# A change to a kernel

A Trainium2 kernel in Tile. Each change is traced through the code before it is run; then its result is given, and at the end why.

## The inputs

From the reference program:

~~~python
D_MODEL = 2048
BATCH = 1
SEQ = 256
DEPTH = 1
MEM_LEN = 256
CHUNK = 64
RET_HEADS = 4
RET_DK = 256
RET_DV = 256
GLA_HEADS = 4
GLA_DK = 128
GLA_DV = 256
GLA_LOWRANK = 16
GLA_TAU = 16.0
MIX_WIDTH = RET_HEADS * RET_DV + GLA_HEADS * GLA_DV
ROPE_BASE = 10000.0
MEM_HEADS = 4
MEM_HEAD_DIM = D_MODEL // MEM_HEADS
N_GROUPS = 4
EXPERTS_PER_GROUP = 8
N_EXPERTS = N_GROUPS * EXPERTS_PER_GROUP
EXPERT_FF = 512
FINE_TOP_K = 2
MOE_BLOCK = 128
LN_EPS = 1e-5
DEEPNORM_ALPHA = (2 * DEPTH) ** 0.25
DEEPNORM_BETA = (8 * DEPTH) ** -0.25
IN_SIZES = (RET_HEADS * RET_DK, RET_HEADS * RET_DK, RET_HEADS * RET_DV, RET_HEADS * RET_DV,
            GLA_HEADS * GLA_DK, GLA_HEADS * GLA_DK, GLA_HEADS * GLA_DV, GLA_HEADS * GLA_DV,
            GLA_LOWRANK)
IN_WIDTH = sum(IN_SIZES)
kernel_name = "hymba_retnet_gla_hmoe_deepnorm"
_drawn_inputs = setup_inputs
def setup_inputs(seed: int = 0) -> dict:
    key = jax.random.key(seed)
    ks = jax.random.split(key, 26)
    nrm = jax.random.normal
    L, D = DEPTH, D_MODEL
    offset = jax.random.randint(ks[2], (BATCH, 1), 0, 1024, dtype=jnp.int32)
    positions = offset + jnp.arange(SEQ, dtype=jnp.int32)[None, :]
    return {
        "x": nrm(ks[0], (BATCH, SEQ, D), jnp.float32),
        "mem": nrm(ks[1], (BATCH, MEM_LEN, D), jnp.float32),
        "positions": positions,
        "w_in": nrm(ks[3], (L, D, IN_WIDTH)) * D ** -0.5,
        "w_gla_a2": nrm(ks[4], (L, GLA_LOWRANK, GLA_HEADS * GLA_DK)) * GLA_LOWRANK ** -0.5,
        "b_gla_a": 0.1 * nrm(ks[5], (L, GLA_HEADS * GLA_DK)),
        "g_gla_norm": 1.0 + 0.02 * nrm(ks[6], (L, GLA_DV)),
        "w_mix_out": nrm(ks[7], (L, MIX_WIDTH, D)) * MIX_WIDTH ** -0.5 * DEEPNORM_BETA,
        "ln1_g": 1.0 + 0.02 * nrm(ks[8], (L, D)),
        "ln1_b": 0.02 * nrm(ks[9], (L, D)),
        "w_mq": nrm(ks[10], (L, D, D)) * D ** -0.5,
        "w_mk": nrm(ks[11], (L, D, D)) * D ** -0.5,
        "w_mv": nrm(ks[12], (L, D, D)) * D ** -0.5,
        "w_mo": nrm(ks[13], (L, D, D)) * D ** -0.5 * DEEPNORM_BETA,
        "ln2_g": 1.0 + 0.02 * nrm(ks[14], (L, D)),
        "ln2_b": 0.02 * nrm(ks[15], (L, D)),
        "w_route_group": nrm(ks[16], (L, D, N_GROUPS)) * D ** -0.5,
        "b_route_group": 0.01 * nrm(ks[17], (L, N_GROUPS)),
        "w_route_expert": nrm(ks[18], (L, D, N_EXPERTS)) * D ** -0.5,
        "b_route_expert": 0.01 * nrm(ks[19], (L, N_GROUPS, EXPERTS_PER_GROUP)),
        "w_exp_gate": nrm(ks[20], (L, N_EXPERTS, D, EXPERT_FF)) * D ** -0.5,
        "w_exp_up": nrm(ks[21], (L, N_EXPERTS, D, EXPERT_FF)) * D ** -0.5,
        "w_exp_down": nrm(ks[22], (L, N_EXPERTS, EXPERT_FF, D)) * EXPERT_FF ** -0.5 * DEEPNORM_BETA,
        "ln3_g": 1.0 + 0.02 * nrm(ks[23], (L, D)),
        "ln3_b": 0.02 * nrm(ks[24], (L, D)),
    }
def setup_inputs(seed=0):
    import zlib
    import numpy as np
    out = dict(_drawn_inputs(seed))
    spreads = {}
    factors = {'b_gla_a': 4.42,
     'g_gla_norm': 8.0,
     'b_route_group': 26.7,
     'b_route_expert': 13.577,
     'ln3_g': 8.314,
     'ln3_b': 8.186}
    for name, (base, spread) in spreads.items():
        noise = np.random.default_rng([zlib.crc32(name.encode()), seed]).standard_normal(out[name].shape)
        drawn = base * np.exp(spread * noise) if base else spread * noise
        out[name] = __import__('jax').numpy.asarray(drawn.astype(out[name].dtype))
    for name, factor in factors.items():
        out[name] = (out[name] * factor).astype(out[name].dtype)
    return out
~~~

## The kernel

This version passes the check below.

~~~python
import math
from contextlib import ExitStack
import numpy as np
import concourse.bass as bass
import concourse.tile as tile
from concourse import mybir
from concourse._compat import with_exitstack
F32 = mybir.dt.float32
F32R = mybir.dt.float32r
I32 = mybir.dt.int32
AF = mybir.ActivationFunctionType
OP = mybir.AluOpType
AX = mybir.AxisListType
PSUM = bass.MemoryType.PSUM
D = 2048
T = 256
EPS = 1e-5
ALPHA = 2.0 ** 0.25
NE = 32
FF = 512
CAP = 32
NU = 19
def bcast_rows(ap1d, n, off=0, parts=128):
    return bass.AP(tensor=ap1d.tensor, offset=ap1d.offset + off, ap=[[0, parts], [1, n]])
@with_exitstack
def layer(ctx: ExitStack, tc: tile.TileContext, a, out, dbg=None):
    nc = tc.nc
    pe, act, dve, pool, sp = nc.tensor, nc.scalar, nc.vector, nc.gpsimd, nc.sync
    cp = ctx.enter_context(tc.tile_pool(name="cp", bufs=1))
    up = ctx.enter_context(tc.tile_pool(name="up", bufs=NU))
    sm = ctx.enter_context(tc.tile_pool(name="sm", bufs=2))
    ps = ctx.enter_context(tc.tile_pool(name="ps", bufs=4, space=PSUM))
    ctx.enter_context(tc.manual_schedule())
    if dbg is None:
        dbg = lambda *_: None
    def unit(shape, dt=F32, name="u"):
        return up.tile(shape, dt, name=name, tag="u")
    def s1(name, shape=(128, T), dt=F32):
        return sm.tile(list(shape), dt, name=name, tag="s1", bufs=6)
    def s2(name, shape=(128, 2, T), dt=F32):
        return sm.tile(list(shape), dt, name=name, tag="s2", bufs=10)
    def acc_ps(shape=(128, 512)):
        return ps.tile(list(shape), F32, name="acc", tag="acc")
    def aux_ps(shape):
        return ps.tile(list(shape), F32, name="aux", tag="aux")
    mm = pe.matmul
    x2 = a["x"][0]
    mem2 = a["mem"][0]
    w_in = a["w_in"][0]
    w_mix, w_mq, w_mk, w_mv, w_mo = (a[n][0] for n in ("w_mix_out", "w_mq", "w_mk", "w_mv", "w_mo"))
    pieces, raws, splits = [], {}, {}
    state = dict(loaded=0, split=0, ahead=2)
    def dense_piece(w, c0, nk, ncol, k0):
        ap = w.rearrange("(k p) f -> p k f", p=128)[:, k0:k0 + nk, c0:c0 + ncol]
        def load():
            t = unit([128, nk, ncol], name="wr")
            sp.dma_start(out=t, in_=ap)
            return t
        pieces.append((load, nk, ncol))
        return len(pieces) - 1
    def ensure_load(n):
        while state["loaded"] < min(n, len(pieces)):
            i = state["loaded"]
            raws[i] = pieces[i][0]()
            state["loaded"] += 1
    def ensure_split(n):
        while state["split"] < min(n, state["ndense"]):
            i = state["split"]
            ensure_load(i + 1)
            _, nk, ncol = pieces[i]
            hi = unit([128, nk, ncol], F32R, name="wh")
            lo = unit([128, nk, ncol], F32R, name="wl")
            act.activation(hi, raws[i], AF.Copy)
            dve.tensor_tensor(lo, raws[i], hi.bitcast(F32), op=OP.subtract)
            splits[i] = (hi, lo)
            del raws[i]
            state["split"] += 1
    def get_split(i):
        ensure_split(i + 2)
        ensure_load(i + 2 + state["ahead"])
        return splits.pop(i)
    bgq = []
    flags = set()
    def need(f):
        while f not in flags:
            yield False
    def step():
        for g in list(bgq):
            try:
                if next(g) is not False:
                    return True
            except StopIteration:
                bgq.remove(g)
                return True
        return False
    def drain(gens=None):
        if gens is None:
            while bgq:
                assert step(), "background stuck"
        else:
            for g in gens:
                for r in g:
                    assert r is not False
    def l1_block(ids, xT, evac, nbg=2):
        accs = [acc_ps() for _ in range(2)]
        for q, i in enumerate(ids):
            hi, lo = get_split(i)
            for kc in range(4):
                xt = xT[q][:, kc]
                for t in range(2):
                    xh, xl = xt[:, 0, t * 128:(t + 1) * 128], xt[:, 1, t * 128:(t + 1) * 128]
                    mm(accs[t], xh, hi[:, kc], start=(q == 0 and kc == 0), stop=False)
                    mm(accs[t], xh, lo[:, kc], start=False, stop=False)
                    mm(accs[t], xl, hi[:, kc], start=False, stop=(q == 3 and kc == 3))
            for _ in range(nbg):
                step()
        evac(accs)
    def l2_block(ids, xT, evac, nbg=2):
        accs = [acc_ps() for _ in range(2)]
        for q, i in enumerate(ids):
            hi, lo = get_split(i)
            for kc in range(8):
                K = q * 8 + kc
                xt = xT[K // 4][:, K % 4]
                for f in range(2):
                    wh, wl = hi[:, kc, f * 128:(f + 1) * 128], lo[:, kc, f * 128:(f + 1) * 128]
                    if K < 15:
                        mm(accs[f].rearrange("p (a b) -> p a b", a=2), wh, xt, start=(K == 0), stop=False)
                        mm(accs[f][:, :T], wl, xt[:, 0], start=False, stop=False)
                    else:
                        mm(accs[f][:, :T], wl, xt[:, 0], start=False, stop=False)
                        mm(accs[f].rearrange("p (a b) -> p a b", a=2), wh, xt, start=False, stop=True)
            for _ in range(nbg):
                step()
        evac(accs)
    def l2_sum(dst, acc, scale=None):
        t = s1("l2t")
        if scale is None:
            act.activation(t, acc[:, T:], AF.Copy)
            dve.tensor_tensor(dst, acc[:, :T], t, op=OP.add)
        else:
            act.activation(t, acc[:, T:], AF.Copy, scale=scale)
            dve.scalar_tensor_tensor(dst, acc[:, :T], scale, t, op0=OP.mult, op1=OP.add)
    def l1_ids(w, c0):
        return [dense_piece(w, c0, 4, 512, 4 * q) for q in range(4)]
    def l2_ids(w, c0):
        return [dense_piece(w, c0, 8, 256, 8 * q) for q in range(2)]
    ident = cp.tile([128, 128], F32, name="ident")
    ij = cp.tile([128, T], F32, name="ij")
    pool.iota(ij, pattern=[[1, T]], base=0, channel_multiplier=-1, allow_small_or_imprecise_dtypes=True)
    dve.tensor_scalar(ident, ij[:, :128], 0.0, None, op0=OP.is_equal)
    xtok = [unit([128, D], name=f"xtok{t}") for t in range(2)]
    for t in range(2):
        for c in range(2):
            sp.dma_start(out=xtok[t][:, c * 1024:(c + 1) * 1024],
                         in_=x2[t * 128:(t + 1) * 128, c * 1024:(c + 1) * 1024])
    eps_t = cp.tile([128, 1], F32, name="eps_t")
    pool.memset(eps_t, EPS)
    ones = cp.tile([128, 128], F32, name="ones")
    pool.memset(ones, 1.0)
    RQ, RK, RV, RG, GQ, GK, GV, GG, GL = 0, 1024, 2048, 3072, 4096, 4608, 5120, 6144, 7168
    ids = {}
    for h in range(2):
        ids["gq", h] = l2_ids(w_in, GQ + 256 * h)
        ids["gk", h] = l2_ids(w_in, GK + 256 * h)
    for b in range(2):
        ids["gv", b] = l1_ids(w_in, GV + 512 * b)
    for b in range(2):
        ids["rv", b] = l1_ids(w_in, RV + 512 * b)
    for h in range(4):
        ids["rk", h] = l2_ids(w_in, RK + 256 * h)
        ids["rq", h] = l2_ids(w_in, RQ + 256 * h)
    for b in range(2):
        ids["rg", b] = l1_ids(w_in, RG + 512 * b)
    for b in range(2):
        ids["gg", b] = l1_ids(w_in, GG + 512 * b)
    NK1 = 3
    for b in range(NK1):
        ids["mk", b] = l2_ids(w_mk, 256 * b)
    for b in range(4):
        ids["mix", b] = l1_ids(w_mix, 512 * b)
    for b in range(NK1, 8):
        ids["mk", b] = l2_ids(w_mk, 256 * b)
    for b in range(4):
        ids["mv", b] = l1_ids(w_mv, 512 * b)
    for b in range(8):
        ids["mq", b] = l2_ids(w_mq, 256 * b)
    for b in range(4):
        ids["mo", b] = l1_ids(w_mo, 512 * b)
    state["ndense"] = len(pieces)
    def make_T(src, dst, affine=None, eng_alt=False):
        for q in range(8):
            p = aux_ps([128, 2, T])
            for k in range(2):
                kc = 2 * q + k
                for t in range(2):
                    pe.transpose(p[:, k, t * 128:(t + 1) * 128], src[t][:, kc * 128:(kc + 1) * 128], ident)
            d = dst[q // 2][:, (q % 2) * 2:(q % 2) * 2 + 2]
            if affine is None:
                act.activation(d[:, :, 0], p, AF.Copy)
                dve.tensor_tensor(d[:, :, 1], p, d[:, :, 0].bitcast(F32), op=OP.subtract)
            else:
                g, b = affine
                f = s2("fT")
                for k in range(2):
                    kc = 2 * q + k
                    dve.tensor_scalar(f[:, k], p[:, k], g[:, kc:kc + 1], b[:, kc:kc + 1], op0=OP.mult, op1=OP.add)
                act.activation(d[:, :, 0], f, AF.Copy)
                dve.tensor_tensor(d[:, :, 1], f, d[:, :, 0].bitcast(F32), op=OP.subtract)
            yield True
    def split_T(name):
        return [unit([128, 4, 2, T], F32R, name=f"{name}{i}") for i in range(4)]
    xT = split_T("xT")
    gen = make_T(xtok, xT)
    ensure_load(3)
    for _ in gen:
        pass
    ensure_split(2)
    pos_i = cp.tile([128, T], I32, name="pos_i")
    pool.dma_start(pos_i, bcast_rows(a["positions"][0], T))
    invf = cp.tile([128, 1], F32, name="invf")
    pool.dma_start(invf, a["inv_freq"])
    wgl = cp.tile([128, 16, 16], F32, name="wgl")
    pool.dma_start(wgl, w_in.rearrange("(k p) f -> p k f", p=128)[:, :, GL:GL + 16])
    wa2 = cp.tile([17, 512], F32, name="wa2")
    pool.dma_start(wa2[:16], a["w_gla_a2"][0])
    pool.dma_start(wa2[16:17], a["b_gla_a"])
    gnb = cp.tile([128, 256], F32, name="gnb")
    pool.dma_start(gnb, bcast_rows(a["g_gla_norm"][0], 256))
    lnr = cp.tile([32, 128], F32, name="lnr")
    pool.dma_start(lnr[0:16], a["ln1_g"].rearrange("l (k p) -> (l k) p", p=128))
    pool.dma_start(lnr[16:32], a["ln1_b"].rearrange("l (k p) -> (l k) p", p=128))
    ln2g = cp.tile([128, 16], F32, name="ln2g")
    pool.dma_start(ln2g, a["ln2_g"].rearrange("l (p k) -> (l p) k", k=16))
    ln2b = cp.tile([128, 16], F32, name="ln2b")
    pool.dma_start(ln2b, a["ln2_b"].rearrange("l (p k) -> (l p) k", k=16))
    wr = cp.tile([128, 16, 36], F32, name="wr")
    pool.dma_start(wr[:, :, 0:4], a["w_route_group"][0].rearrange("(p k) f -> p k f", k=16))
    pool.dma_start(wr[:, :, 4:36], a["w_route_expert"][0].rearrange("(p k) f -> p k f", k=16))
    br = cp.tile([128, 36], F32, name="br")
    pool.dma_start(br[:, 0:4], bcast_rows(a["b_route_group"][0], 4))
    pool.dma_start(br[:, 4:36], bcast_rows(a["b_route_expert"][0].rearrange("g e -> (g e)"), 32))
    glh = cp.tile([128, 16, 16], F32R, name="glh")
    gll = cp.tile([128, 16, 16], F32R, name="gll")
    act.activation(glh, wgl, AF.Copy)
    dve.tensor_tensor(gll, wgl, glh.bitcast(F32), op=OP.subtract)
    causal = cp.tile([128, T], F32, name="causal")
    ymask = cp.tile([128, 8, 128], mybir.dt.uint8, name="ymask")
    sincos = cp.tile([128, 2, T], F32, name="sincos")
    Dm = cp.tile([128, 4, 384], F32, name="Dm")
    def bg_consts():
        dve.tensor_scalar(causal, ij, 0.0, None, op0=OP.is_ge)
        ii = s1("ii", (128, 2, 128), I32)
        pool.iota(ii[:, 0], pattern=[[1, 128]], base=0, channel_multiplier=0)
        pool.iota(ii[:, 1], pattern=[[0, 128]], base=0, channel_multiplier=1)
        xo = s1("xo", (128, 128), I32)
        dve.tensor_tensor(xo, ii[:, 0], ii[:, 1], op=OP.bitwise_xor)
        xf = s1("xf", (128, 128))
        dve.tensor_copy(xf, xo)
        dve.tensor_tensor(xf, xf, causal[:, :128], op=OP.mult)
        dve.tensor_copy(ymask[:, 0], causal[:, :128])
        for l in range(7):
            dve.tensor_scalar(ymask[:, 1 + l], xf, float(2 ** l), None, op0=OP.is_ge)
        yield True
        ang = s1("ang")
        nn = s1("nn")
        dve.tensor_copy(ang, pos_i)
        dve.tensor_scalar(ang, ang, invf, None, op0=OP.mult)
        MAGIC = 12582912.0
        dve.tensor_scalar(nn, ang, float(np.float32(1.0 / (2 * math.pi))), MAGIC, op0=OP.mult, op1=OP.add)
        dve.tensor_scalar(nn, nn, MAGIC, None, op0=OP.subtract)
        c1 = 6.28125
        r = 2 * math.pi - c1
        c2 = float(np.float32(math.floor(r * 2 ** 21) / 2 ** 21))
        c3 = float(np.float32(r - c2))
        for c in (c1, c2, c3):
            dve.scalar_tensor_tensor(ang, nn, -c, ang, op0=OP.mult, op1=OP.add)
        yield True
        PI = 3.1415925
        cc = s1("cc")
        dve.tensor_scalar(cc, ang, math.pi / 2, None, op0=OP.add)
        dve.tensor_scalar(nn, cc, math.pi, -2 * math.pi, op0=OP.is_gt, op1=OP.mult)
        dve.tensor_tensor(cc, cc, nn, op=OP.add)
        dve.tensor_scalar(cc, cc, PI, -PI, op0=OP.min, op1=OP.max)
        dve.tensor_scalar(ang, ang, PI, -PI, op0=OP.min, op1=OP.max)
        act.activation(sincos[:, 0], cc, AF.Sin)
        act.activation(sincos[:, 1], ang, AF.Sin)
        yield True
        rel = s1("rel")
        dve.tensor_scalar(rel, ij, 0.0, None, op0=OP.max)
        for h in range(4):
            lg = float(np.log1p(-np.exp2(np.float32(-5.0 - h))).astype(np.float32))
            e = s1("dexp")
            act.activation(e, rel, AF.Exp, scale=lg)
            dve.scalar_tensor_tensor(Dm[:, h, :T], e, 0.0625, causal, op0=OP.mult, op1=OP.mult)
            dve.tensor_copy(Dm[:, h, T:], Dm[:, h, :128])
            if h % 2:
                yield True
        flags.add("consts")
        yield True
    gqk = unit([128, 2, 4, T], name="gqk")
    vt = [unit([128, D], name=f"vt{t}") for t in range(2)]
    mixed = [unit([128, D], name=f"mixed{t}") for t in range(2)]
    rstat = cp.tile([128, 2, 4, 2], F32, name="rstat")
    gss = cp.tile([128, 2, 4], F32, name="gss")
    rrs = cp.tile([128, 2, 8], F32, name="rrs")
    def bg_gla():
        yield from need("glr")
        yield from need("consts")
        pg = aux_ps([128, 2, 16])
        for t in range(2):
            for kc in range(16):
                xt = xT[kc // 4][:, kc % 4]
                xh, xl = xt[:, 0, t * 128:(t + 1) * 128], xt[:, 1, t * 128:(t + 1) * 128]
                mm(pg[:, t], xh, glh[:, kc], start=(kc == 0), stop=False)
                mm(pg[:, t], xh, gll[:, kc], start=False, stop=False)
                mm(pg[:, t], xl, glh[:, kc], start=False, stop=(kc == 15))
        glr = sm.tile([128, 2, 16], F32, name="glr", bufs=1)
        act.activation(glr, pg, AF.Copy)
        yield True
        pt = aux_ps([16, T])
        for t in range(2):
            pe.transpose(pt[:, t * 128:(t + 1) * 128], glr[:, t], ident)
        glrT = cp.tile([32, T], F32, name="glrT")
        pool.memset(glrT, 1.0)
        act.activation(glrT[:16], pt, AF.Copy)
        yield True
        lx = unit([128, 2, 2, 512], name="lx")
        la, ex = lx[:, 0], lx[:, 1]
        for t in range(2):
            pz = aux_ps([128, 512])
            mm(pz, glrT[:17, t * 128:(t + 1) * 128], wa2, start=True, stop=True)
            dve.tensor_scalar(la[:, t], pz, 0.0, None, op0=OP.min)
            act.activation(ex[:, t], pz, AF.Abs)
        yield True
        act.activation(ex, ex, AF.Exp, scale=-1.0)
        act.activation(ex, ex, AF.Ln, bias=1.0)
        dve.tensor_tensor(la, la, ex, op=OP.subtract)
        yield True
        gbE = unit([128, 2, 4, T], name="gbE")
        gb, E = gbE[:, 0], gbE[:, 1]
        for hp in range(2):
            pb = aux_ps([128, 2, T])
            for k in range(2):
                h = 2 * hp + k
                mm(pb[:, k], la[:, 0, h * 128:(h + 1) * 128], causal, start=True, stop=False)
                mm(pb[:, k, 128:], la[:, 1, h * 128:(h + 1) * 128], causal[:, :128], start=False, stop=True)
            act.activation(gb[:, 2 * hp:2 * hp + 2], pb, AF.Copy)
        yield True
        yield from need("gqk")
        dbg("gb", gb)
        gq, gk = gqk[:, 0], gqk[:, 1]
        Sa = unit([128, 3, 4, 128], name="Sa")
        S = [Sa[:, c] for c in range(3)]
        QK = [unit([128, 2, 4, T], name=f"QK{i}") for i in range(2)]
        QL = [t[:, 0] for t in QK]
        KL = [t[:, 1] for t in QK]
        levels = [1, 2, 4, 8, 16, 32, 64]
        def scores(qs, ks, mi):
            for c in range(2):
                p = aux_ps([128, 4, 128])
                for h in range(4):
                    mm(p[:, h], ks[:, h, c * 128:(c + 1) * 128], qs[:, h, c * 128:(c + 1) * 128],
                       start=True, stop=True)
                dve.copy_predicated(S[c], ymask[:, mi][:, None, :].to_broadcast([128, 4, 128]), p)
        def prep(li):
            l = levels[li]
            q, k = QL[li % 2], KL[li % 2]
            bv = gb.rearrange("p h (n two l) -> p (h n) two l", two=2, l=l)
            ev = E.rearrange("p h (n two l) -> p (h n) two l", two=2, l=l)
            n = 4 * T // (2 * l)
            ref = bv[:, :, 0, l - 1:l].to_broadcast([128, n, l])
            dve.tensor_tensor(ev[:, :, 0], ref, bv[:, :, 0], op=OP.subtract)
            dve.tensor_tensor(ev[:, :, 1], bv[:, :, 1], ref, op=OP.subtract)
            act.activation(E, E, AF.Exp, scale=1.0 / 16.0)
            if li < 2:
                dve.tensor_tensor(q, gq, E, op=OP.mult)
                dve.tensor_tensor(k, gk, E, op=OP.mult)
            else:
                v = lambda t: t.rearrange("p h (n two l) -> p (h n) two l", two=2, l=l)
                dve.tensor_tensor(v(q)[:, :, 1], v(gq)[:, :, 1], ev[:, :, 1], op=OP.mult)
                dve.tensor_tensor(v(k)[:, :, 0], v(gk)[:, :, 0], ev[:, :, 0], op=OP.mult)
        for c in range(3):
            pool.memset(S[c], 0.0)
        prep(0)
        yield True
        scores(gq, gk, 0)
        yield True
        for li in range(7):
            if li + 1 < 7:
                prep(li + 1)
            yield True
            scores(QL[li % 2], KL[li % 2], li + 1)
            yield True
        ref = gb[:, :, 127:128].to_broadcast([128, 4, 128])
        dve.tensor_tensor(E[:, :, :128], ref, gb[:, :, :128], op=OP.subtract)
        dve.tensor_tensor(E[:, :, 128:], gb[:, :, 128:], ref, op=OP.subtract)
        act.activation(E, E, AF.Exp, scale=1.0 / 16.0)
        dve.tensor_tensor(QL[0][:, :, 128:], gq[:, :, 128:], E[:, :, 128:], op=OP.mult)
        dve.tensor_tensor(KL[0][:, :, :128], gk[:, :, :128], E[:, :, :128], op=OP.mult)
        yield True
        p = aux_ps([128, 4, 128])
        for h in range(4):
            mm(p[:, h], KL[0][:, h, :128], QL[0][:, h, 128:], start=True, stop=True)
        act.activation(S[2], p, AF.Copy)
        yield True
        yield from need("gv")
        for hp in range(2):
            for t in range(2):
                po = aux_ps([128, 2, 256])
                for k in range(2):
                    h = 2 * hp + k
                    vs = slice(1024 + h * 256, 1024 + (h + 1) * 256)
                    if t == 0:
                        mm(po[:, k], S[0][:, h], vt[0][:, vs], start=True, stop=True)
                    else:
                        mm(po[:, k], S[2][:, h], vt[0][:, vs], start=True, stop=False)
                        mm(po[:, k], S[1][:, h], vt[1][:, vs], start=False, stop=True)
                for k in range(2):
                    h = 2 * hp + k
                    jk = s1("jk")
                    act.activation(jk, po[:, k], AF.Square, accum_out=gss[:, t, h:h + 1])
                dve.tensor_tensor(mixed[t][:, 1024 + hp * 512:1024 + (hp + 1) * 512].rearrange("p (a b) -> p a b", a=2),
                                  po, gnb[:, None, :].to_broadcast([128, 2, 256]), op=OP.mult)
                yield True
        g2 = sm.tile([128, 2, 4], F32, name="g2", bufs=1)
        act.activation(g2, gss, AF.Sqrt, bias=eps_t, scale=1.0 / 256.0)
        dve.reciprocal(rrs[:, :, 4:8], g2)
        flags.add("gla")
        yield True
    rot = {}
    def rotary(h, which):
        def evac(accs):
            t = s2("rt")
            for f in range(2):
                l2_sum(t[:, f], accs[f])
            u = s2("ru")
            w = s2("rw")
            dve.tensor_tensor(u, t, sincos[:, 0:1].to_broadcast([128, 2, T]), op=OP.mult)
            dve.tensor_tensor(w, t, sincos[:, 1:2].to_broadcast([128, 2, T]), op=OP.mult)
            r = s2("r" + which)
            dve.tensor_tensor(r[:, 0], u[:, 0], w[:, 1], op=OP.subtract)
            dve.tensor_tensor(r[:, 1], w[:, 0], u[:, 1], op=OP.add)
            rot[which, h] = r
            flags.add((which, h))
        return evac
    def bg_ret(h):
        yield from need(("q", h))
        q, k = rot["q", h], rot["k", h]
        p = aux_ps([128, 384])
        for d in range(2):
            mm(p[:, :T], k[:, d, :128], q[:, d], start=(d == 0), stop=(d == 1))
        for d in range(2):
            mm(p[:, T:], k[:, d, 128:], q[:, d, 128:], start=(d == 0), stop=(d == 1))
        s = s2("rS", (128, 384))
        dve.tensor_tensor(s, p, Dm[:, h], op=OP.mult)
        yield True
        vs = slice(h * 256, (h + 1) * 256)
        po = aux_ps([128, 2, 256])
        mm(po[:, 0], s[:, :128], vt[0][:, vs], start=True, stop=True)
        mm(po[:, 1], s[:, 128:256], vt[0][:, vs], start=True, stop=False)
        mm(po[:, 1], s[:, 256:], vt[1][:, vs], start=False, stop=True)
        for t in range(2):
            st = sm.tile([128, 6], F32, name="st", bufs=2)
            dve.bn_stats(st, po[:, t])
            dve.bn_aggr(rstat[:, t, h], st)
            act.activation(mixed[t][:, vs], po[:, t], AF.Copy)
        yield True
        if h == 3:
            r2 = sm.tile([128, 2, 4], F32, name="r2", bufs=1)
            act.activation(r2, rstat[:, :, :, 1], AF.Sqrt, bias=eps_t)
            dve.reciprocal(rrs[:, :, 0:4], r2)
            for t in range(2):
                for hh in range(4):
                    m = mixed[t][:, hh * 256:(hh + 1) * 256]
                    dve.tensor_scalar(m, m, rstat[:, t, hh, 0:1], rrs[:, t, hh:hh + 1],
                                      op0=OP.subtract, op1=OP.mult)
            flags.add("ret")
            yield True
    def ev_gqk(which, hp):
        def evac(accs):
            for f in range(2):
                h = 2 * hp + f
                l2_sum(gqk[:, which, h], accs[f], scale=128.0 ** -0.5 if which == 0 else None)
        return evac
    def ev_v(c0):
        def evac(accs):
            for t in range(2):
                act.activation(vt[t][:, c0:c0 + 512], accs[t], AF.Copy)
        return evac
    def ev_gate(c0, gla):
        def evac(accs):
            for t in range(2):
                g = s2("sg", (128, 512))
                act.activation(g, accs[t], AF.Silu)
                m = mixed[t][:, c0:c0 + 512]
                if not gla:
                    dve.tensor_tensor(m, m, g, op=OP.mult)
                else:
                    for k in range(2):
                        h = 4 + (c0 - 1024) // 256 + k
                        mk = m[:, k * 256:(k + 1) * 256]
                        dve.scalar_tensor_tensor(mk, mk, rrs[:, t, h:h + 1], g[:, k * 256:(k + 1) * 256],
                                                 op0=OP.mult, op1=OP.mult)
        return evac
    bgq.append(bg_consts())
    flags.add("glr")
    bgq.append(bg_gla())
    for h in range(4):
        bgq.append(bg_ret(h))
    for h in range(2):
        l2_block(ids["gq", h], xT, ev_gqk(0, h))
        l2_block(ids["gk", h], xT, ev_gqk(1, h))
    flags.add("gqk")
    for b in range(2):
        l1_block(ids["gv", b], xT, ev_v(1024 + 512 * b))
    flags.add("gv")
    for b in range(2):
        l1_block(ids["rv", b], xT, ev_v(512 * b))
    for h in range(4):
        l2_block(ids["rk", h], xT, rotary(h, "k"))
        l2_block(ids["rq", h], xT, rotary(h, "q"))
    drain()
    for b in range(2):
        l1_block(ids["rg", b], xT, ev_gate(512 * b, False))
    dbg("gla_raw", mixed[1])
    mtok = [unit([128, D], name=f"mtok{t}") for t in range(2)]
    for t in range(2):
        sp.dma_start(out=mtok[t], in_=mem2[t * 128:(t + 1) * 128])
    memT = split_T("memT")
    bgq.append(make_T(mtok, memT))
    for b in range(2):
        l1_block(ids["gg", b], xT, ev_gate(1024 + 512 * b, True))
    drain()
    dbg("mixed0", mixed[0])
    dbg("mixed1", mixed[1])
    mT = split_T("mT")
    bgq.append(make_T(mixed, mT))
    kT = [unit([128, 8, T], name=f"kT{i}") for i in range(2)]
    def ev_k(b):
        def evac(accs):
            for f in range(2):
                i = 2 * b + f
                l2_sum(kT[i // 8][:, i % 8], accs[f])
        return evac
    for b in range(NK1):
        l2_block(ids["mk", b], memT, ev_k(b))
    drain()
    h1 = [unit([128, D], name=f"h1_{t}") for t in range(2)]
    lnst = cp.tile([128, 2, 4, 6], F32, name="lnst")
    lnmv = cp.tile([128, 2, 2], F32, name="lnmv")
    lnrs = cp.tile([128, 2, 2], F32, name="lnrs")
    def load_res(b):
        xr = unit([128, 2, 1024], name="xr")
        sp.dma_start(out=xr, in_=x2.rearrange("(t p) d -> p t d", p=128)[:, :, 1024 * b:1024 * b + 1024])
        return xr
    def ev_mix(b, xr):
        def evac(accs):
            for t in range(2):
                d = h1[t][:, 512 * b:512 * b + 512]
                dve.scalar_tensor_tensor(d, xr[:, t, (b % 2) * 512:(b % 2) * 512 + 512], ALPHA, accs[t], op0=OP.mult, op1=OP.add)
                dve.bn_stats(lnst[:, t, b], d)
        return evac
    def ln_rstd():
        for t in range(2):
            dve.bn_aggr(lnmv[:, t], lnst[:, t].rearrange("p a b -> p (a b)"))
        act.activation(lnrs[:, :, 0], lnmv[:, :, 1], AF.Sqrt, bias=eps_t)
        dve.reciprocal(lnrs[:, :, 1], lnrs[:, :, 0])
    def normalize(h):
        ln_rstd()
        nb = sm.tile([128, 1], F32, name="nb", bufs=2)
        dve.scalar_tensor_tensor(nb, lnmv[:, 1, 0:1], -1.0, lnrs[:, 1, 1:2], op0=OP.mult, op1=OP.mult)
        act.activation(h[1], h[1], AF.Identity, scale=lnrs[:, 1, 1:2], bias=nb)
        dve.tensor_scalar(h[0], h[0], lnmv[:, 0, 0:1], lnrs[:, 0, 1:2], op0=OP.subtract, op1=OP.mult)
    for b in range(4):
        if b % 2 == 0:
            xr = load_res(b // 2)
        l1_block(ids["mix", b], mT, ev_mix(b, xr))
    pl = aux_ps([128, 32])
    pe.transpose(pl, lnr, ident[:32, :32])
    ln1T = cp.tile([128, 32], F32, name="ln1T")
    act.activation(ln1T, pl, AF.Copy)
    normalize(h1)
    h1T = split_T("h1T")
    bgq.append(make_T(h1, h1T, affine=(ln1T[:, 0:16], ln1T[:, 16:32])))
    vm = [unit([128, D], name=f"vm{t}") for t in range(2)]
    def ev_vm(b):
        def evac(accs):
            for t in range(2):
                act.activation(vm[t][:, 512 * b:512 * b + 512], accs[t], AF.Copy)
        return evac
    for b in range(NK1, 8):
        l2_block(ids["mk", b], memT, ev_k(b))
    drain()
    def bg_affine(h, g1, b1, scale=None):
        gt = unit([128, D], name="lng")
        bt = unit([128, D], name="lnb")
        sp.dma_start(out=gt, in_=bcast_rows(g1, D))
        sp.dma_start(out=bt, in_=bcast_rows(b1, D))
        yield True
        for t in range(2):
            for c in range(2):
                s = slice(c * 1024, (c + 1) * 1024)
                pool.tensor_tensor(h[t][:, s], h[t][:, s], gt[:, s], op=OP.mult)
                yield True
                pool.tensor_tensor(h[t][:, s], h[t][:, s], bt[:, s], op=OP.add)
                yield True
    for b in range(4):
        l1_block(ids["mv", b], memT, ev_vm(b))
    bgq.append(bg_affine(h1, a["ln1_g"][0], a["ln1_b"][0]))
    oT = split_T("oT")
    ISC = 512.0 ** -0.5
    qTs = {}
    def ev_q(b):
        h, half = divmod(b, 2)
        def evac(accs):
            if half == 0:
                qTs[h] = unit([128, 4, T], name="qT")
            for f in range(2):
                l2_sum(qTs[h][:, 2 * half + f], accs[f])
        return evac
    def bg_att(h):
        q = qTs[h]
        p = aux_ps([128, 2, T])
        for t in range(2):
            for f in range(4):
                i = 4 * h + f
                mm(p[:, t], q[:, f, t * 128:(t + 1) * 128], kT[i // 8][:, i % 8], start=(f == 0), stop=(f == 3))
        mx = sm.tile([128, 4, 2], F32, name="mx", bufs=2)
        dve.tensor_reduce(mx[:, 0], p, axis=AX.X, op=OP.max)
        dve.tensor_scalar(mx[:, 1], mx[:, 0], -ISC, None, op0=OP.mult)
        pr = s2("pr")
        for t in range(2):
            act.activation(pr[:, t], p[:, t], AF.Exp, bias=mx[:, 1, t:t + 1], scale=ISC,
                           accum_out=mx[:, 2, t:t + 1])
        dve.reciprocal(mx[:, 3], mx[:, 2])
        for t in range(2):
            dve.tensor_scalar(pr[:, t], pr[:, t], mx[:, 3, t:t + 1], None, op0=OP.mult)
        yield True
        pp = aux_ps([128, 2, T])
        for m in range(2):
            for t in range(2):
                pe.transpose(pp[:, m, t * 128:(t + 1) * 128], pr[:, t, m * 128:(m + 1) * 128], ident)
        pT = s2("pT")
        act.activation(pT, pp, AF.Copy)
        yield True
        for fp in range(2):
            po = aux_ps([128, 2, T])
            for k in range(2):
                i = 4 * h + 2 * fp + k
                for m in range(2):
                    mm(po[:, k], vm[m][:, i * 128:(i + 1) * 128], pT[:, m], start=(m == 0), stop=(m == 1))
            d = oT[h][:, 2 * fp:2 * fp + 2]
            act.activation(d[:, :, 0], po, AF.Copy)
            dve.tensor_tensor(d[:, :, 1], po, d[:, :, 0].bitcast(F32), op=OP.subtract)
            yield True
    for b in range(8):
        l2_block(ids["mq", b], h1T, ev_q(b))
        if b % 2:
            bgq.append(bg_att(b // 2))
    drain()
    h2 = [unit([128, D], name=f"h2_{t}") for t in range(2)]
    def ev_mo(b):
        def evac(accs):
            for t in range(2):
                d = h2[t][:, 512 * b:512 * b + 512]
                dve.scalar_tensor_tensor(d, h1[t][:, 512 * b:512 * b + 512], ALPHA, accs[t],
                                         op0=OP.mult, op1=OP.add)
                dve.bn_stats(lnst[:, t, b], d)
        return evac
    wg, wu, wd = a["w_exp_gate"][0], a["w_exp_up"][0], a["w_exp_down"][0]
    eids = {}
    def gu_piece(e, q):
        def load():
            t = unit([128, 2, 2, FF], name="gu")
            for s, w in ((0, wg), (1, wu)):
                sp.dma_start(out=t[:, :, s], in_=w[e].rearrange("(p k) f -> p k f", k=16)[:, 2 * q:2 * q + 2])
            return t
        pieces.append((load, 0, 0))
        return len(pieces) - 1
    def dn_piece(e, k):
        def load():
            t = unit([128, D], name="dn")
            sp.dma_start(out=t, in_=wd[e][k * 128:(k + 1) * 128])
            return t
        pieces.append((load, 0, 0))
        return len(pieces) - 1
    for e in range(NE):
        eids[e] = [gu_piece(e, q) for q in range(8)], [dn_piece(e, k) for k in range(4)]
    for b in range(4):
        l1_block(ids["mo", b], oT, ev_mo(b))
    ensure_load(state["ndense"] + 10)
    dbg("h1", h1[1])
    normalize(h2)
    dbg("n2", h2[0])
    hT = [unit([128, 8, T], name=f"hT{i}") for i in range(2)]
    for q in range(8):
        p = aux_ps([128, 2, T])
        for k in range(2):
            kc = 2 * q + k
            for t in range(2):
                pe.transpose(p[:, k, t * 128:(t + 1) * 128], h2[t][:, kc::16], ident)
        for k in range(2):
            kc = 2 * q + k
            d = hT[kc // 8][:, kc % 8]
            if k:
                act.activation(d, p[:, k], AF.Identity, scale=ln2g[:, kc:kc + 1], bias=ln2b[:, kc:kc + 1])
            else:
                dve.tensor_scalar(d, p[:, k], ln2g[:, kc:kc + 1], ln2b[:, kc:kc + 1], op0=OP.mult, op1=OP.add)
    pr_ = [aux_ps([128, 36]) for _ in range(2)]
    for kc in range(16):
        for t in range(2):
            mm(pr_[t], hT[kc // 8][:, kc % 8, t * 128:(t + 1) * 128], wr[:, kc], start=(kc == 0), stop=(kc == 15))
    rt = ctx.enter_context(tc.tile_pool(name="rt", bufs=1))
    def r(shape, name):
        return rt.tile([128] + shape, F32, name=name)
    desc = r([8], "desc")
    pool.iota(desc, pattern=[[-1, 8]], base=8, channel_multiplier=0, allow_small_or_imprecise_dtypes=True)
    io1 = r([CAP], "io1")
    pool.iota(io1, pattern=[[1, CAP]], base=1, channel_multiplier=0, allow_small_or_imprecise_dtypes=True)
    ustr = r([128], "ustr")
    dve.tensor_scalar(ustr, ij[:, :128], 0.0, None, op0=OP.is_gt)
    lg = r([2, 36], "lg")
    for t in range(2):
        dve.tensor_tensor(lg[:, t], pr_[t], br, op=OP.add)
    dbg("lg", lg)
    def bc(ap, shape):
        return ap.to_broadcast([128] + shape)
    def softmax(dst, src, n, nm):
        m, s = r([2, 1], nm + "m"), r([2, 1], nm + "s")
        dve.tensor_reduce(m, src, axis=AX.X, op=OP.max)
        dve.tensor_tensor(dst, src, bc(m, [2, n]), op=OP.subtract)
        act.activation(dst, dst, AF.Exp)
        dve.tensor_reduce(s, dst, axis=AX.X, op=OP.add)
        dve.reciprocal(s, s)
        dve.tensor_tensor(dst, dst, bc(s, [2, n]), op=OP.mult)
    def first_max(oh, p, n, nm):
        m, k = r([2, 1], nm + "x"), r([2, 1], nm + "k")
        dve.tensor_reduce(m, p, axis=AX.X, op=OP.max)
        dve.tensor_tensor(oh, p, bc(m, [2, n]), op=OP.is_equal)
        dve.tensor_tensor(oh, oh, bc(desc[:, None, :n], [2, n]), op=OP.mult)
        dve.tensor_reduce(k, oh, axis=AX.X, op=OP.max)
        dve.tensor_tensor(oh, oh, bc(k, [2, n]), op=OP.is_equal)
        return m
    pgr, oh4 = r([2, 4], "pgr"), r([2, 4], "oh4")
    softmax(pgr, lg[:, :, 0:4], 4, "g")
    psel = first_max(oh4, pgr, 4, "g")
    fsel4, fsel = r([2, 8, 4], "fsel4"), r([2, 8], "fsel")
    dve.tensor_tensor(fsel4, lg[:, :, 4:36].rearrange("p t (g e) -> p t e g", g=4),
                      bc(oh4[:, :, None, :], [2, 8, 4]), op=OP.mult)
    dve.tensor_reduce(fsel, fsel4, axis=AX.X, op=OP.add)
    p8, o1, o2 = r([2, 8], "p8"), r([2, 8], "o1"), r([2, 8], "o2")
    softmax(p8, fsel, 8, "f")
    m1 = first_max(o1, p8, 8, "f1")
    p8b = r([2, 8], "p8b")
    dve.scalar_tensor_tensor(p8b, o1, -2.0, p8, op0=OP.mult, op1=OP.add)
    m2 = first_max(o2, p8b, 8, "f2")
    A = r([2, NE], "A")
    a8 = r([2, 8], "a8")
    dve.tensor_tensor(a8, o1, o2, op=OP.add)
    A4 = A.rearrange("p t (g e) -> p t g e", g=4)
    for t in range(2):
        dve.tensor_tensor(A4[:, t], bc(oh4[:, t, :, None], [4, 8]), bc(a8[:, t, None, :], [4, 8]), op=OP.mult)
    prk = aux_ps([128, 2, NE])
    mm(prk[:, 0], ustr, A[:, 0], start=True, stop=True)
    mm(prk[:, 1], ones, A[:, 0], start=True, stop=False)
    mm(prk[:, 1], ustr, A[:, 1], start=False, stop=True)
    rk1 = r([2, NE], "rk1")
    dve.scalar_tensor_tensor(rk1, prk, 1.0, A, op0=OP.add, op1=OP.mult)
    dbg("rk1", rk1)
    P = unit([128, 2, NE, CAP], name="P")
    def onehot(e0, e1):
        for t in range(2):
            dve.tensor_tensor(P[:, t, e0:e1], bc(io1[:, None, :], [e1 - e0, CAP]),
                              bc(rk1[:, t, e0:e1, None], [e1 - e0, CAP]), op=OP.is_equal)
    GB = 4
    NB = NE // GB
    xe = {}
    def gather(b, evals=2):
        t_ = unit([128, 16, GB * CAP], name="xe")
        for q in range(4):
            p = aux_ps([128, 4, GB * CAP])
            for k in range(4):
                kc = 4 * q + k
                for t in range(2):
                    mm(p[:, k], h2[t][:, kc::16], P[:, t, b * GB:(b + 1) * GB],
                       start=(t == 0), stop=(t == 1))
            for k in range(4):
                kc = 4 * q + k
                if k % 2:
                    act.activation(t_[:, kc], p[:, k], AF.Identity, scale=ln2g[:, kc:kc + 1], bias=ln2b[:, kc:kc + 1])
                else:
                    dve.tensor_scalar(t_[:, kc], p[:, k], ln2g[:, kc:kc + 1], ln2b[:, kc:kc + 1],
                                      op0=OP.mult, op1=OP.add)
            yield True
        xe[b] = t_
    onehot(0, GB)
    for _ in gather(0):
        pass
    onehot(GB, NE)
    W = r([2, NE], "W")
    den, w8, w8b = r([2, 1], "den"), r([2, 8], "w8"), r([2, 8], "w8b")
    dve.tensor_tensor(den, m1, m2, op=OP.add)
    dve.reciprocal(den, den)
    dve.tensor_tensor(den, den, psel, op=OP.mult)
    dve.tensor_tensor(m1, m1, den, op=OP.mult)
    dve.tensor_tensor(m2, m2, den, op=OP.mult)
    dve.tensor_tensor(w8, o1, bc(m1, [2, 8]), op=OP.mult)
    dve.tensor_tensor(w8b, o2, bc(m2, [2, 8]), op=OP.mult)
    dve.tensor_tensor(w8, w8, w8b, op=OP.add)
    W4 = W.rearrange("p t (g e) -> p t g e", g=4)
    for t in range(2):
        dve.tensor_tensor(W4[:, t], bc(oh4[:, t, :, None], [4, 8]), bc(w8[:, t, None, :], [4, 8]), op=OP.mult)
    dbg("W", W)
    GT = unit([128, NB, T], name="GT")
    def bg_gt():
        Pg = unit([128, 2, NE, CAP], name="Pg")
        for t in range(2):
            dve.tensor_tensor(Pg[:, t], P[:, t], bc(W[:, t, :, None], [NE, CAP]), op=OP.mult)
        yield True
        for g in range(0, NB, 2):
            p = aux_ps([128, 2, T])
            for k in range(2):
                for t in range(2):
                    pe.transpose(p[:, k, t * 128:(t + 1) * 128],
                                 Pg[:, t, (g + k) * 4:(g + k + 1) * 4], ident)
            act.activation(GT[:, g:g + 2], p, AF.Copy)
            yield True
    fo = [unit([128, D], name=f"fo{t}") for t in range(2)]
    def bg_resid():
        gt = unit([128, D], name="lng")
        bt = unit([128, D], name="lnb")
        sp.dma_start(out=gt, in_=bcast_rows(a["ln2_g"][0], D))
        sp.dma_start(out=bt, in_=bcast_rows(a["ln2_b"][0], D))
        yield True
        for t in range(2):
            dve.scalar_tensor_tensor(fo[t], h2[t], ALPHA, gt, op0=OP.mult, op1=OP.mult)
            yield True
            dve.scalar_tensor_tensor(fo[t], bt, ALPHA, fo[t], op0=OP.mult, op1=OP.add)
            yield True
    bgq.append(bg_gt())
    bgq.append(bg_resid())
    state["ahead"] = 10
    ys = {}
    def get_raw(i):
        ensure_load(i + state["ahead"])
        return raws.pop(i)
    def combine(g):
        y = ys.pop(g)
        last = g == NB - 1
        for t in range(2):
            for c in range(4):
                p = aux_ps([128, 512])
                mm(p, GT[:, g, t * 128:(t + 1) * 128], y[:, c * 512:(c + 1) * 512], start=True, stop=True)
                d = fo[t][:, c * 512:(c + 1) * 512]
                dve.tensor_tensor(d, d, p, op=OP.add)
                if last:
                    dve.bn_stats(lnst[:, t, c], d)
                if c % 2 and not last:
                    yield True
    for e in range(NE):
        b, s = divmod(e, GB)
        if s == 1 and b + 1 < NB:
            bgq.append(gather(b + 1))
        gu_ids, dn_ids = eids[e]
        pg = acc_ps([128, 256])
        for q in range(8):
            w = get_raw(gu_ids[q])
            for k in range(2):
                kc = 2 * q + k
                for j in range(4):
                    mm(pg[32 * j:32 * j + 32].rearrange("p (a b) -> p a b", a=2),
                       xe[b][:, kc, s * CAP:(s + 1) * CAP], w[:, k, :, 128 * j:128 * j + 128],
                       start=(kc == 0), stop=(kc == 15))
            step()
        sg = sm.tile([128, 128], F32, name="esg", tag="e", bufs=6)
        act.activation(sg, pg[:, :128], AF.Silu)
        hh = sm.tile([128, 128], F32, name="ehh", tag="e", bufs=6)
        dve.tensor_tensor(hh, pg[:, 128:], sg, op=OP.mult)
        step()
        pt = aux_ps([128, 128])
        pe.transpose(pt, hh, ident)
        hht = sm.tile([128, 128], F32, name="eht", tag="e", bufs=6)
        act.activation(hht, pt, AF.Copy)
        py = acc_ps()
        for k in range(4):
            w = get_raw(dn_ids[k])
            for j in range(4):
                mm(py[32 * j:32 * j + 32], hht[:, 32 * k:32 * k + 32], w[:, 512 * j:512 * j + 512],
                   start=(k == 0), stop=(k == 3))
        if s == 0:
            ys[b] = unit([128, D], name="ys")
        for j in range(4):
            src, dst = py[32 * j:32 * j + 32], ys[b][32 * s:32 * s + 32, 512 * j:512 * j + 512]
            if j % 2:
                act.activation(dst, src, AF.Copy)
            else:
                dve.tensor_copy(dst, src)
        if s == GB - 1:
            bgq.append(combine(b))
        if e == NE - 1:
            g3 = unit([128, D], name="g3")
            b3 = unit([128, D], name="b3")
            sp.dma_start(out=g3, in_=bcast_rows(a["ln3_g"][0], D))
            sp.dma_start(out=b3, in_=bcast_rows(a["ln3_b"][0], D))
    drain()
    ln_rstd()
    for c in range(4):
        for t in range(2):
            d = fo[t][:, c * 512:(c + 1) * 512]
            sl = slice(c * 512, (c + 1) * 512)
            dve.scalar_tensor_tensor(d, d, lnmv[:, t, 0:1], g3[:, sl], op0=OP.subtract, op1=OP.mult)
            dve.scalar_tensor_tensor(d, d, lnrs[:, t, 1:2], b3[:, sl], op0=OP.mult, op1=OP.add)
            sp.dma_start(out=out[0, t * 128:(t + 1) * 128, sl], in_=d)
_INS = ["x", "mem", "positions", "w_in", "w_gla_a2", "b_gla_a", "g_gla_norm", "w_mix_out", "ln1_g", "ln1_b",
        "w_mq", "w_mk", "w_mv", "w_mo", "ln2_g", "ln2_b", "w_route_group", "b_route_group", "w_route_expert",
        "b_route_expert", "w_exp_gate", "w_exp_up", "w_exp_down", "ln3_g", "ln3_b"]
def _consts():
    half = 128
    f = np.float32(10000.0) ** (-np.arange(half, dtype=np.float32) / np.float32(half))
    return {"inv_freq": f.astype(np.float32).reshape(128, 1)}
def kernel(**inputs):
    import concourse.bacc as bacc
    from concourse.bass_utils import run_bass_kernel_spmd
    nc = bacc.Bacc("TRN2", target_bir_lowering=False, num_devices=1)
    arrays, aps = {}, {}
    feed = {n: np.ascontiguousarray(inputs[n]) for n in _INS}
    feed.update(_consts())
    for n, v in feed.items():
        arrays[f"in_{n}"] = v
        aps[n] = nc.dram_tensor(f"in_{n}", v.shape, mybir.dt.from_np(v.dtype), kind="ExternalInput").ap()
    out = nc.dram_tensor("out_0", (1, T, D), F32, kind="ExternalOutput").ap()
    with tile.TileContext(nc) as tc:
        layer(tc, aps, out)
    r = run_bass_kernel_spmd(nc, [arrays], core_ids=[0])
    return r.results[0]["out_0"]
~~~

## The check

Each version is built for the chip and then run in the instruction-level simulator with its race detector on. The run must end, and the outputs must be finite and agree with the reference within bounds. A version can fail by a data race, a semaphore race, a deadlock, NaN or inf, wrong values, a read of memory that it has not written, or a refusal by the build. The simulator fills memory that was never written with NaN and refuses most reads of bytes that still belong to an earlier tile. Tile gives a tile its slot at its first write; tiles of one tag take their slots in the order in which the code first writes them, while other ready work may be reordered; a deadlock over slots is found when the kernel is built.

## Change 1, to the kernel above

~~~diff
--- before.py
+++ after.py
@@ -4,6 +4,7 @@
 import concourse.bass as bass
 import concourse.tile as tile
 from concourse import mybir
+from concourse.bass import ds
 from concourse._compat import with_exitstack
 F32 = mybir.dt.float32
 F32R = mybir.dt.float32r
@@ -19,6 +20,8 @@
 NE = 32
 FF = 512
 CAP = 32
+FIRST = 32
+OV_AT = 30
 NU = 19
 def bcast_rows(ap1d, n, off=0, parts=128):
     return bass.AP(tensor=ap1d.tensor, offset=ap1d.offset + off, ap=[[0, parts], [1, n]])
@@ -38,7 +41,7 @@
     def s1(name, shape=(128, T), dt=F32):
         return sm.tile(list(shape), dt, name=name, tag="s1", bufs=6)
     def s2(name, shape=(128, 2, T), dt=F32):
-        return sm.tile(list(shape), dt, name=name, tag="s2", bufs=10)
+        return sm.tile(list(shape), dt, name=name, tag="s2", bufs=9)
     def acc_ps(shape=(128, 512)):
         return ps.tile(list(shape), F32, name="acc", tag="acc")
     def aux_ps(shape):
@@ -813,6 +816,92 @@
         dve.tensor_tensor(W4[:, t], bc(oh4[:, t, :, None], [4, 8]), bc(w8[:, t, None, :], [4, 8]), op=OP.mult)
     dbg("W", W)
     GT = unit([128, NB, T], name="GT")
+    pct = aux_ps([128, NE])
+    mm(pct, ones, A[:, 0], start=True, stop=False)
+    mm(pct, ones, A[:, 1], start=False, stop=True)
+    cmx, thr, nov = r([1], "cmx"), r([8], "thr"), r([1], "nov")
+    dve.tensor_reduce(cmx, pct, axis=AX.X, op=OP.max)
+    pool.iota(thr, pattern=[[CAP, 8]], base=FIRST, channel_multiplier=0, allow_small_or_imprecise_dtypes=True)
+    dve.tensor_scalar(thr, thr, cmx, None, op0=OP.is_lt)
+    dve.tensor_reduce(nov, thr, axis=AX.X, op=OP.add)
+    nit = rt.tile([128, 1], I32, name="nit")
+    dve.tensor_scalar(nit, nov, float(NE), None, op0=OP.mult)
+    cur = r([2], "cur")
+    pool.memset(cur[:, 0:1], 0.0)
+    pool.memset(cur[:, 1:2], float(FIRST))
+    ioe = r([NE], "ioe")
+    pool.iota(ioe, pattern=[[1, NE]], base=0, channel_multiplier=0, allow_small_or_imprecise_dtypes=True)
+    def overflow():
+        n = nc.values_load(nit[0:1, 0:1], min_val=0, max_val=8 * NE,
+                           skip_runtime_bounds_check_because="a sum of eight comparisons times NE")
+        with tc.For_i(0, n, 1) as i:
+            e = i % NE
+            sel, rs, ws, ge = r([NE], "osel"), r([2, 1], "ors"), r([2, 1], "ows"), r([1], "oge")
+            jk = r([2, NE], "ojk")
+            dve.tensor_scalar(sel, ioe, cur[:, 0:1], None, op0=OP.is_equal)
+            for dst, src in ((rs, rk1), (ws, W)):
+                dve.tensor_tensor(jk, src, bc(sel[:, None, :], [2, NE]), op=OP.mult)
+                dve.tensor_reduce(dst, jk, axis=AX.X, op=OP.add)
+            dve.tensor_scalar(rs, rs, cur[:, 1:2], None, op0=OP.subtract)
+            oP, oG = r([2, CAP], "oP"), r([2, CAP], "oG")
+            for t in range(2):
+                dve.tensor_scalar(oP[:, t], ov1, rs[:, t], None, op0=OP.is_equal)
+                dve.tensor_scalar(oG[:, t], oP[:, t], ws[:, t], None, op0=OP.mult)
+            dve.tensor_scalar(cur[:, 0:1], cur[:, 0:1], 1.0, None, op0=OP.add)
+            dve.tensor_scalar(ge, cur[:, 0:1], float(NE), None, op0=OP.is_ge)
+            for k, v in ((0, -float(NE)), (1, float(CAP))):
+                dve.scalar_tensor_tensor(cur[:, k:k + 1], ge, v, cur[:, k:k + 1], op0=OP.mult, op1=OP.add)
+            px = aux_ps([128, 16, CAP])
+            for kc in range(16):
+                for t in range(2):
+                    mm(px[:, kc], h2[t][:, kc::16], oP[:, t], start=(t == 0), stop=(t == 1))
+            ox = s2("ox", (128, 16, CAP))
+            for kc in range(16):
+                dve.tensor_scalar(ox[:, kc], px[:, kc], ln2g[:, kc:kc + 1], ln2b[:, kc:kc + 1],
+                                  op0=OP.mult, op1=OP.add)
+            pt = aux_ps([CAP, T])
+            for t in range(2):
+                pe.transpose(pt[:, t * 128:(t + 1) * 128], oG[:, t], ident)
+            oGT = s1("oGT", (CAP, T))
+            act.activation(oGT, pt, AF.Copy)
+            pg = acc_ps([128, 256])
+            for q in range(8):
+                w = unit([128, 2, 2, FF], name="gu")
+                for s, ww in ((0, wg), (1, wu)):
+                    sp.dma_start(out=w[:, :, s], in_=ww[ds(e, 1)].rearrange("o (p k) f -> p (o k) f", k=16)[:, 2 * q:2 * q + 2])
+                for k in range(2):
+                    kc = 2 * q + k
+                    for j in range(4):
+                        mm(pg[32 * j:32 * j + 32].rearrange("p (a b) -> p a b", a=2),
+                           ox[:, kc], w[:, k, :, 128 * j:128 * j + 128], start=(kc == 0), stop=(kc == 15))
+            sg = sm.tile([128, 128], F32, name="esg", tag="e", bufs=6)
+            act.activation(sg, pg[:, :128], AF.Silu)
+            hh = sm.tile([128, 128], F32, name="ehh", tag="e", bufs=6)
+            dve.tensor_tensor(hh, pg[:, 128:], sg, op=OP.mult)
+            ph = aux_ps([128, 128])
+            pe.transpose(ph, hh, ident)
+            hht = sm.tile([128, 128], F32, name="eht", tag="e", bufs=6)
+            act.activation(hht, ph, AF.Copy)
+            py = acc_ps()
+            for k in range(4):
+                w = unit([128, D], name="dn")
+                sp.dma_start(out=w, in_=wd[ds(e, 1)].rearrange("o (k p) f -> p (o k) f", p=128)[:, k])
+                for j in range(4):
+                    mm(py[32 * j:32 * j + 32], hht[:, 32 * k:32 * k + 32], w[:, 512 * j:512 * j + 512],
+                       start=(k == 0), stop=(k == 3))
+            oy = unit([CAP, D], name="oy")
+            for j in range(4):
+                act.activation(oy[:, 512 * j:512 * j + 512], py[32 * j:32 * j + 32], AF.Copy)
+            for t in range(2):
+                for c in range(4):
+                    p = aux_ps([128, 512])
+                    mm(p, oGT[:, t * 128:(t + 1) * 128], oy[:, c * 512:(c + 1) * 512], start=True, stop=True)
+                    d = fo[t][:, c * 512:(c + 1) * 512]
+                    dve.tensor_tensor(d, d, p, op=OP.add)
+    ov1 = r([CAP], "ov1")
+    pool.iota(ov1, pattern=[[1, CAP]], base=1, channel_multiplier=0, allow_small_or_imprecise_dtypes=True)
+    if FIRST < CAP:
+        pool.memset(io1[:, FIRST:], -1.0)
     def bg_gt():
         Pg = unit([128, 2, NE, CAP], name="Pg")
         for t in range(2):
@@ -898,6 +987,8 @@
                 dve.tensor_copy(dst, src)
         if s == GB - 1:
             bgq.append(combine(b))
+        if e == OV_AT:
+            overflow()
         if e == NE - 1:
             g3 = unit([128, D], name="g3")
             b3 = unit([128, D], name="b3")
~~~

### Trace

1. Hunks in order.
   - An import of `ds`, and the constants `FIRST = 32` and `OV_AT = 30`.
   - Tag `s2` goes from 10 to 9 bufs of 2048 B.
   - After `GT`: an aux bank `pct`, the `rt` tiles `cmx, thr, nov, nit, cur, ioe`, then `overflow()`, with a runtime loop using aux, acc, `u`, `s1`, `s2`, `e` and new `rt` tiles. `ov1` follows, and a memset guarded by `FIRST < CAP`.
   - After expert 30, `overflow()` is called.

2. `s2` with 9 slots: can the background queue hold too many rotary tiles? Each of the first four l2 blocks makes 4 `step()` calls, so 16 before flag `gqk`. `bg_consts` has 6 yields plus its stop (7), then `bg_gla` takes 5 and blocks. The gv blocks give 16 steps: prep and scores up to the last level. The rv blocks give 16 more, and gla needs about 8 of them (two remaining, four output pairs, the final yield, the stop). It is therefore finished before `rk,0`. `bg_ret(0)` opens after the `rq,0` evacuation and needs 3 steps, while `rk,1` supplies 4. At a q evacuation the live set is k plus `rt, ru, rw, rq`, five tiles, and `rS` comes later. The last head is drained with q, k and `rS`. Five is under nine. `fT`, `pr`, `pT` and `sg` hold fewer.

3. Space, in bytes per partition, small tiles padded to 32.
   - `u` 19×8192 = 155648; `s1` 6144; `s2` 9×2048 = 18432; `e` 3072; other `sm` tiles 384.
   - `cp`: 24192, with `Dm` 6144, `wr` 2304, `wa2` 2048 and `sincos` 2048 the largest.
   - Old `rt`: 2912.
   - New `rt`: eight small tiles 256; `ioe`, `osel`, `ov1` 384; `ojk`, `oP`, `oG` 768; together 1408.
   - Sum: 212192. The Trainium skill's SBUF page gives about 208 KiB usable. It fits by about 600. The earlier version comes to 212832, so the `s2` cut pays for the new tiles.

4. Trip count. `mm(pct, ones, A[:, 0])` and `A[:, 1]` put the expert totals on all 128 partitions; `cmx` is their maximum. `thr` holds 32, 64, ..., 256, compared with `is_lt`. A maximum of 32 or less gives `nov = 0` and n = 0; 33 gives 1 and n = 32; 256 gives 7 and n = 224, under the stated 256. `nit` is int32 and holds an exact multiple of 32. All of these are written before `values_load`.

5. Does the loop select the right tokens? `cur` starts at (0, 32). Trip 0: `sel` picks expert 0, `i % NE` is 0. `rs` is the one-based rank minus 32, so rank 33 meets `ov1` value 1, and ranks 1..32 or 0 give values at or below 0 and match nothing. The main path covers 1..32 through `io1`, so no token is counted twice. Trip 17: `cur` 17 and e 17. Trip 31: `cur[:, 0]` becomes 32, `ge` is 1, and `cur` becomes (0, 64). Trip 32: e = 0, base 64. The DRAM index and the SBUF counter stay together.

6. `ov1` is defined after the function body but before the call at e = 30, and its iota is issued before then. The memset of `io1[:, FIRST:]` is skipped since 32 < 32 is false; nothing alters the main one-hot.

7. PSUM. `px` [128,16,32] fp32 is 2048 B, exactly one bank. Its 16 groups open and close one after another on disjoint columns. The PSUM page says a start flag clears bits and not data over the bank, so the closed groups keep their sums. `pg` keeps four groups open, each in its own 32-partition quadrant; the same page keeps quadrants independent. `py` is the same with 512 columns. aux takes `px, pt, ph` and eight `p` in turn, each consumed before four later ones exist; acc takes two.

8. Operand shapes. `h2[t][:, kc::16]` is [128,128] against `oP[:, t]` [128,32]. `oG[:, t]` transposes to [32,128]. `oGT` [32,128] against `oy` [32,512] contracts over 32 partitions, both from partition 0. `py[32j:...]` is copied to `oy` partitions 0..31 by ScalarE, which may read PSUM. No Pool instruction or DMA touches PSUM. Two-input VectorE instructions take at most one PSUM tensor. `rs[:, t]` and `ws[:, t]` are [128,1] fp32.

9. DMA shapes. `ww[ds(e, 1)]` rearranged to `p (o k) f` and sliced gives [128,2,512], equal to `w[:, :, s]`; the row order p·16+k matches `h2[:, kc::16]`. The down weight gives [128,2048] with row k·128+p, matching `hht[:, 32k:...]`, where transposed columns 32j..32j+31 are FF block j. The index stays within 0..31. The implementation of `ds`, modulo and `values_load` is not printed.

10. `u` slots at the call. Live: `h2` two, `GT`, `fo` two, `xe[7]`, `ys[7]`, seven tiles. `P` is last read by `gather(7)`, queued at e = 25 and done within that expert's 9 steps. `combine(6)`, queued after e = 27, needs 5 steps and ends in e = 28, freeing `ys[6]`. The last `get_raw` loads through i+9, leaving 9 raw tiles. 7+9 = 16, so 3 of 19 are free. In the body, eight `gu`, four `dn` and `oy` rotate through them; each raw is read before the next need, and `oy` needs one beside finished `dn` tiles. No cycle appears. The longer life of `h2` adds nothing at the earlier peak, since `gather(7)` reads it there too.

11. `fo`: `bg_resid` was drained from the queue long before e = 30, so its initial writes precede the loop's `d + p`. The final `bn_stats` sits in `combine(7)`, queued after e = 31, so LN statistics include the overflow. With zero trips, `fo` is untouched and no loop-only tile is read later. `ys[7]` rows 96..127 are written after the loop, before `combine(7)`.

12. Is anything unordered around the loop? Prefetched raws and `ys[7]` cross it, and `cur` is carried between trips. All are tile accesses, whose semaphores the framework derives, with a full drain and barrier at each back edge. No hand-written wait exists to go wrong.

13. Weighing: the arithmetic, slots, banks and bytes close. The riskiest new access is the weight load at the runtime index `ds(e, 1)`, closed by `e = i % NE`. What remains is the unseen handling of a runtime loop under `manual_schedule`. The forecast is a pass.

Verdict before the run: it passes the check (chance of passing: 77 in 100).

### Result

The version deadlocked.

~~~text
DeadlockException: Deadlock detected!
Tile gu_10857 (needed by I-10768, BassTileLoopBlock from kernel.py::837) is waiting for a slot of tag 'u' of pool 'up' (bufs=19); only 16 of that tag's slots are held (by GT_6253, dn_10751, fo0_6273, fo1_6274, gu_10666, gu_10677, gu_10688, gu_10699, gu_10710, gu_10730, gu_10737, gu_10744, h2_0_5486, h2_1_5487, xe_9938, ys_10504), but this control-flow block can't start until as many are free as its body uses.
If the tiles on a line above must be live at the same time, raise bufs= for their tag or give some of them another tag.
  line 1024, in kernel: with tile.TileContext(nc) as tc:
~~~

## Trying a fix

The message says that the loop block, I-10768, may start only once tag `u` has as many free slots as its body uses. Sixteen of 19 are held: `GT`, `fo` two, `h2` two, `xe`, `ys`, and nine prefetched raws (eight `gu`, `dn_10751`), so three are free. Added lines `w = unit([128, 2, 2, FF], name="gu")`, `w = unit([128, D], name="dn")` and `oy` create 8 + 4 + 1 = 13 tiles per trip. Step 10 let them rotate through three slots; the entry rule does not allow that. No held tile is released while the block waits, since the loop body itself reads `h2`, and expert 31 and `combine(7)` follow it. Dropping all prefetch would free only 12. The body itself must need at most three: two weight tiles written in turn, plus `oy`.

~~~diff
--- before.py
+++ after.py
@@ -864,8 +864,9 @@
                 pe.transpose(pt[:, t * 128:(t + 1) * 128], oG[:, t], ident)
             oGT = s1("oGT", (CAP, T))
+            wb = [unit([128, D], name=f"ow{i_}") for i_ in range(2)]
             act.activation(oGT, pt, AF.Copy)
             pg = acc_ps([128, 256])
             for q in range(8):
-                w = unit([128, 2, 2, FF], name="gu")
+                w = wb[q % 2].rearrange("p (k s f) -> p k s f", k=2, s=2)
                 for s, ww in ((0, wg), (1, wu)):
                     sp.dma_start(out=w[:, :, s], in_=ww[ds(e, 1)].rearrange("o (p k) f -> p (o k) f", k=16)[:, 2 * q:2 * q + 2])
@@ -885,5 +886,5 @@
             py = acc_ps()
             for k in range(4):
-                w = unit([128, D], name="dn")
+                w = wb[k % 2]
                 sp.dma_start(out=w, in_=wd[ds(e, 1)].rearrange("o (k p) f -> p (o k) f", p=128)[:, k])
                 for j in range(4):
~~~

The body now creates two weight tiles and `oy`, three tiles of tag `u` against three free slots, so even a count of every tile fits, with none spare. Each reload waits for the matmuls that read the previous contents, a dependency Tile derives. The view keeps 2·2·512 = 2048 columns, and bytes per partition do not change. The other tags were not named in the message. What remains is the exact fit and a later fault in the runtime loop that the deadlock hid. Chance of passing: 82 in 100.

The patched version passed the check.

The run confirms that three body tiles of tag `u` fit the three free slots; the patched version was not run on a chip. The patch cures the fault for the check, and gives up only separate tiles for the 12 weight loads of a trip. "The body itself must need at most three" is too strict: less prefetch would allow a larger body. No message prints the trip count, so the run need not have exercised the body.

## Why change 1 failed

The deciding rule is the message's own: this runtime loop starts only when tag `u` has as many free slots as its body uses. The message does not print that number; the code creates 13 tiles of tag `u` in the changed body, so at most 13, and three in the patched body. Before the change no runtime loop stood here. The unrolled expert loop takes each slot at its tile's first write, so `state["ahead"] = 10` could safely fill the tag.

On a chip. The build stops while the instructions are being ordered, so no program exists and nothing reaches a chip.

The trace in hindsight. Step 10 went wrong. Its count was right: "7+9 = 16, so 3 of 19 are free". It then said that the body's tiles "rotate through them" and that "No cycle appears". That assumed a runtime loop takes slots one at a time, like the unrolled expert loop, and can start with three.

Setting the 13 tiles that the body of `with tc.For_i(0, n, 1) as i:` creates against the 3 free ones, with `if e == OV_AT:` reached before expert 31's reads, would have raised the question.

Step 12 saw that prefetched raws cross the loop but considered only their ordering, not the slots they hold at entry. Step 13 said that the slots close, which rests on step 10 and is false with it. It left runtime-loop handling as a vague remainder and did not connect it to step 10.

To carry over. When a runtime loop is put into a kernel, count the slots of each tag held at the loop's entry by tiles, prefetched ones included, that the loop or later code still uses. Compare the free remainder with the tiles of that tag that the whole body creates, because a loop block can be kept from starting when fewer are free.
